# A change to a kernel

A Trainium2 kernel in Tile. Each change is traced through the code before it is run; then its result is given, and at the end why.

## The inputs

From the reference program:

~~~python
D_MODEL = 1024
BATCH = 1
SEQ = 512
DEPTH = 2
CHUNK = 64
N_A = DEPTH // 2
N_B = DEPTH - N_A
HGRN_EXPAND = 128
HGRN_HEADS = D_MODEL // 128
HGRN_FDIM = HGRN_HEADS * HGRN_EXPAND
HGRN_VDIM = D_MODEL // HGRN_HEADS
DIFF_HEADS = D_MODEL // 128
DIFF_HEAD_DIM = D_MODEL // DIFF_HEADS // 2
Q_BLOCK = 128
REL_BUCKETS = 32
REL_MAX_DIST = 128
D_FF = 4 * D_MODEL
EPS = 1e-6
NEG_INF = -1e30
DEPTH_2 = 1
MEM_LEN = 256
ATTN_HEADS = 16
ATTN_KV_HEADS = 4
HEAD_DIM = 64
WINDOW = 128
BLOCK = 128
SSD_EXPAND = 2
D_INNER = SSD_EXPAND * D_MODEL
SSD_HEAD_DIM = 64
SSD_HEADS = D_INNER // SSD_HEAD_DIM
SSD_GROUPS = 8
D_STATE = 128
CONV_K = 5
CHUNK_2 = 128
X_HEADS = 4
X_HEAD_DIM = 128
D_FF_2 = 4 * D_MODEL
Q_W = ATTN_HEADS * HEAD_DIM
KV_W = ATTN_KV_HEADS * HEAD_DIM
BC_W = SSD_GROUPS * D_STATE
XBC_W = D_INNER + 2 * BC_W
DT_W = 2 * SSD_HEADS
GATE_W = 2 * D_MODEL
OFF_K = Q_W
OFF_V = OFF_K + KV_W
OFF_Z = OFF_V + KV_W
OFF_XBC = OFF_Z + D_INNER
OFF_DT = OFF_XBC + XBC_W
def setup_inputs(seed=0):
    out = dict(first_inputs(seed))
    for name, value in second_inputs(seed + 1).items():
        if name != "x":
            out[name + "_2"] = value
    return out
def setup_inputs(seed=0):
    import zlib
    import numpy as np
    out = dict(_drawn_inputs(seed))
    spreads = {}
    factors = {'b_norm_pre': 3.893,
     'norm_mix_2': 7.063,
     'attn_sink_2': 8.0,
     'conv_b_2': 8.0,
     'd_skip_2': 8.0,
     'ssd_norm_2': 8.0,
     'norm_cross_2': 8.0,
     'norm_mem_2': 8.0,
     'norm_ffn_2': 4.789,
     'norm_final_2': 2.932}
    for name, (base, spread) in spreads.items():
        noise = np.random.default_rng([zlib.crc32(name.encode()), seed]).standard_normal(out[name].shape)
        drawn = base * np.exp(spread * noise) if base else spread * noise
        out[name] = __import__('jax').numpy.asarray(drawn.astype(out[name].dtype))
    for name, factor in factors.items():
        out[name] = (out[name] * factor).astype(out[name].dtype)
    return out
~~~

## The kernel

This version passes the check below. Parts that the changes do not touch are left out, as marked.

~~~python
import math
from contextlib import ExitStack
import numpy as np
import concourse.bass as bass
import concourse.tile as tile
from concourse import mybir
F32 = mybir.dt.float32
F32R = mybir.dt.float32r
U8 = mybir.dt.uint8
AF = mybir.ActivationFunctionType
ALU = mybir.AluOpType
AX = mybir.AxisListType
PSUM = bass.MemoryType.PSUM
DRAM = bass.MemoryType.DRAM
P = 128
S = 512
D = 1024
NT = 4
EPS = 1e-6
BIG = 1e30
def shape_constants():
    s = np.arange(P)[:, None]
    t = np.arange(P)[None, :]
    ident = np.eye(P, dtype=np.float32)
# ... lines 25 to 52 left out
class Weights:
    def __init__(s, nc, raw_p, spl_p, specs, live, raws):
        s.nc, s.raw_p, s.spl_p, s.specs, s.live, s.raws = nc, raw_p, spl_p, specs, live, raws
        s.half = [(i, j) for i, sp in enumerate(specs) for j in range(s._parts(sp))]
        s.first = []
        n = 0
        for sp in specs:
            s.first.append(n)
            n += s._parts(sp)
        s.first.append(n)
        s.raw, s.hl = {}, {}
        s.n_dma = s.n_spl = s.n_get = 0
# ... lines 65 to 83 left out
    def _split(s, q):
        i, j = s.half[q]
        name, nk, cols = s.specs[i][:3]
        gain = s.specs[i][3] if len(s.specs[i]) > 3 else None
# ... lines 88 to 118 left out
    def get(s, name, hold=None):
        i = s.n_get
        assert s.specs[i][0] == name, (s.specs[i][0], name)
        s.n_get += 1
        s.ahead(i if hold is None else hold)
        assert len(s.hl[i]) == s._parts(s.specs[i]), name
        r = s.hl.pop(i)
        return [(h[:, k], l[:, k]) for h, l in r for k in range(h.shape[1])]
class Work:
    def __init__(s, t, words):
        s.t, s.words = t, words
        s.phase()
# ... lines 131 to 134 left out
    def get(s, tag, words, bufs=1):
        if tag not in s.tags:
            s.tags[tag] = [s.pos, words, bufs, 0]
            s.pos += words * bufs
            assert s.pos <= s.words, (tag, s.pos, s.words)
        e = s.tags[tag]
        assert e[1] == words and e[2] == bufs
        o = e[0] + (e[3] % bufs) * words
        e[3] += 1
        return s.t[:, o:o + words]
# ... lines 145 to 155 left out
def body(ctx, tc, I, out, dbg=None, stop=None):
# ... lines 157 to 163 left out
    sm = pool("sm", 6)
# ... lines 165 to 169 left out
    def PS():
        return ps_s.tile([P, 512], F32, tag="s", name="pss")
# ... lines 172 to 174 left out
    def ig(j):
        specs.append((f"i{j}", 8, [(awin, 0, 2048 + 256 * j, 256)]))
    def fq(h):
        specs.append((f"fq{h}", 8, [(awin, 0, 1024 + 128 * h, 128), (awin, 0, 128 * h, 128)]))
    def gg(j):
        specs.append((f"g{j}", 8, [(awin, 0, 3072 + 256 * j, 256)]))
    def full(name, ap, c0, n=256, gain=None):
        specs.append((name, 8, [(ap, 0, c0, n)], gain))
    def halfk(name, ap, k0, ncol=4):
        for u in range(ncol):
            specs.append((f"{name}{u}", 4, [(ap, k0, 256 * u, 256)]))
    def lastk(name, ap, k0):
        for u in range(4):
            specs.append((f"{name}{u}", 2, [(ap, k0 + u // 2 * 2, 512 * (u % 2), 512)]))
    def mlp_specs(pre, up, down):
        for q in range(4):
            for u in range(4):
                full(f"{pre}up{q}{u}", up, q * 1024 + u * 256)
            if q < 3:
                for u in range(4):
                    specs.append((f"{pre}dn{q}{u}", 8, [(down, q * 8, 256 * u, 256)]))
# ... lines 196 to 209 left out
    for u in range(4):
        full(f"bq{u}", I["b_w_q"][0], 256 * u, gain="b_norm_pre")
        full(f"bk{u}", kvw, 256 * u, gain="kv_norm")
        full(f"bv{u}", kvw, 1024 + 256 * u, gain="kv_norm")
# ... lines 214 to 217 left out
    def sxbc(g):
        full(f"sx{g}", win, OFF_X + 256 * g)
        specs.append((f"sbc{g}", 8, [(win, 0, OFF_X + 2048 + 128 * g, 128), (win, 0, OFF_X + 3072 + 128 * g, 128)]))
    def so3(g):
        for u in range(2):
            specs.append((f"so3{g}{u}", 2, [(wssd, 2 * g, 512 * u, 512)]))
    sxbc(0)
    full("dt", win, OFF_DT, 64)
    for g in range(8):
        full(f"sz{g}", win, OFF_Z + 256 * g)
        if g < 7:
            sxbc(g + 1)
        else:
            so3(6)
        if g in (2, 4, 6):
            halfk(f"so{g // 2 - 1}", wssd, 4 * (g // 2 - 1))
    so3(7)
    full("gk", win, OFF_K); full("gv", win, OFF_V)
    for u in range(4):
        full(f"gq{u}", win, 256 * u)
        full(f"gb{u}", win, OFF_G + 1024 + 256 * u)
    for u in range(4):
# ... lines 240 to 252 stand in the diff
    XTh = fix.tile([P, 8, S], F32R, name="XTh")
    XTl = fix.tile([P, 8, S], F32R, name="XTl")
    UAh = fix.tile([P, 4, S], F32R, name="UAh")
    UAl = fix.tile([P, 4, S], F32R, name="UAl")
    ident = const.tile([P, P], F32, name="ident")
    mhalf = const.tile([P, 4], F32, name="mhalf")
    nc.gpsimd.memset(mhalf, -0.5)
    one = const.tile([P, 1], F32, name="one")
    nc.vector.memset(one, 1.0)
    eps = const.tile([P, 1], F32, name="eps")
    nc.scalar.activation(out=eps, in_=one, func=AF.Sqrt)
    nc.vector.memset(eps, EPS)
# ... lines 265 to 267 left out
    nc.sync.dma_start(ident, I["c_ident"])
    WT.load(1)
    load_x(1)
    WT.load(1)
    load_x(2)
    load_x(3)
    WT.ahead(0)
# ... lines 275 to 278 left out
    st = {}
    def open_b():
        st["ctx"] = ExitStack()
        bp = st["ctx"].enter_context(tc.tile_pool(name="bp", bufs=1))
        ev = st["ctx"].enter_context(tc.tile_pool(name="ev", bufs=2))
        st["UBh"] = bp.tile([P, 4, S], F32R, name="UBh")
        st["UBl"] = bp.tile([P, 4, S], F32R, name="UBl")
        st["GP"] = bp.tile([P, D], F32, name="GP")
        st["ev"] = ev
        open_wk()
    def open_wk(rounded=0):
        if "wctx" in st:
# ... lines 291 to 297 stand in the diff
            return [r[:, i:i + 512] for i in range(0, rounded, 512)]
    def close_b():
        st.pop("wctx").close()
        st["ctx"].close()
    open_b()
    ctx.callback(close_b)
    g_first = st["GP"]
    nc.gpsimd.dma_start(g_first, dr(I["a_norm_pre"], 0, [[0, P], [1, D]]))
    def uk(k):
        if k < 4:
            return UAh[:, k], UAl[:, k]
        return st["UBh"][:, k - 4], st["UBl"][:, k - 4]
    def xk(k):
        return XTh[:, k], XTl[:, k]
    def mm3(ps, a, b, first, last):
        nc.tensor.matmul(ps, a[0], b[0], start=first, stop=False)
        nc.tensor.matmul(ps, a[0], b[1], start=False, stop=False)
        nc.tensor.matmul(ps, a[1], b[0], start=False, stop=last)
    def split(dst, src, scale=None):
        hi, lo = dst
        if scale is None:
            nc.scalar.activation(out=hi, in_=src, func=AF.Copy)
            nc.vector.tensor_tensor(out=lo, in0=src, in1=hi.bitcast(F32), op=ALU.subtract)
        else:
            nc.scalar.activation(out=hi, in_=src, func=AF.Copy, scale=scale)
            nc.vector.scalar_tensor_tensor(out=lo, in0=src, scalar=scale, in1=hi.bitcast(F32), op0=ALU.mult, op1=ALU.subtract)
    def split_q(hd, ps):
        for m in range(2):
            r, o = slice(64 * m, 64 * m + 64), slice(64 - 64 * m, 128 - 64 * m)
            q = uk(hd)[m]
            nc.scalar.activation(out=q[r], in_=ps[r], func=AF.Copy, scale=-0.125)
            nc.vector.scalar_tensor_tensor(out=q[o], in0=ps[r], scalar=-0.125, in1=q[r].bitcast(F32), op0=ALU.mult, op1=ALU.subtract)
    def rstd(ss, n, width, k=""):
        sd = sm.tile([P, 8], F32, tag="sd" + k, name="sd")[:, :width]
        nc.scalar.activation(out=sd, in_=ss, func=AF.Sqrt, scale=1.0 / n, bias=eps)
        r = sm.tile([P, 8], F32, tag="rr" + k, name="rr")[:, :width]
        nc.vector.reciprocal(out=r, in_=sd)
# ... lines 335 to 337 left out
    def norm_places(first, n):
        top = st["wk"].top
        st["junk"], st["ag"] = top(1024, first), top(1024, first + 1)
        ys = [top(1024, first + 2 + i) for i in range(n)]
        st["i"] = 0
        def y():
            st["i"] += 1
            i = st["i"] % (n + 2)
            return ys[i] if i < n else ev_y()
        st["y"] = y
    def inv_sqrt(x, width):
        r = sm.tile([P, 8], F32, tag="rr", name="rr")[:, :width]
        nc.gpsimd.tensor_tensor(out=r, in0=x, in1=mhalf[:, :width], op=ALU.pow)
# ... lines 351 to 354 left out
    def ssq(src, k=""):
        ss = sm.tile([P, 8], F32, tag="ss" + k, name="ss")[:, :1]
        nc.scalar.activation(out=st["junk"], in_=src, func=AF.Square, accum_out=ss)
        return ss
    def gains(*aps):
        out = []
        for i, ap in enumerate(aps):
            g = st["wk"].top(1024, i)
            nc.gpsimd.dma_start(g, dr(ap, 0, [[0, P], [1, D]]))
            out.append(g)
        return out
    def norm_T(t, src, gain, dst):
        r = rstd(ssq(src), D, 1)
        y = st["y"]()
        if gain is None:
            nc.vector.tensor_scalar(out=y, in0=src, scalar1=r, scalar2=None, op0=ALU.mult)
        else:
            nc.vector.scalar_tensor_tensor(out=y, in0=src, scalar=r, in1=gain, op0=ALU.mult, op1=ALU.mult)
        for kb in range(2):
            ps = PS()
            for j in range(4):
                k = kb * 4 + j
                nc.tensor.transpose(ps[:, j * P:(j + 1) * P], y[:, k * P:(k + 1) * P], ident)
            dh, dl = dst(kb)
            tk = slice(t * P, (t + 1) * P)
            split((dh[:, :, tk], dl[:, :, tk]), ps.rearrange("p (k n) -> p k n", k=4))
    def XB(kb):
        return XTh[:, 4 * kb:4 * kb + 4], XTl[:, 4 * kb:4 * kb + 4]
    def feat(w, src, evac, n_k=8, width=S):
        for n in range(2):
            ps = PM()
            for k in range(n_k):
                wh, wl = w[k]
                c = slice(n * P, (n + 1) * P)
                mm3(ps[:, :width], (wh[:, c], wl[:, c]), src(k), k == 0, k == n_k - 1)
            evac(n, ps[:, :width])
    def feat_first(ws, src, evacs):
        pss = [[(PM if i == 0 else PS)() for n in range(2)] for i, _ in enumerate(ws)]
        for hf in range(2):
            for w, pp in zip(ws, pss):
                for n in range(2):
                    for k in range(8):
                        wh, wl = w[k]
                        c = slice(n * P, (n + 1) * P)
                        xh, xl = src(k)
                        tk = slice(hf * 256, (hf + 1) * 256)
                        mm3(pp[n][:, tk], (wh[:, c], wl[:, c]), (xh[:, tk], xl[:, tk]), k == 0, k == 7)
        for pp, ev in zip(pss, evacs):
            for n in range(2):
                ev(n, pp[n])
    def tok(w, src, evac, n_k=8, tiles=NT):
        for t in range(0, tiles, 2):
            ps = PM()
            for j in range(2):
                o = ps[:, j * 256:(j + 1) * 256]
                tk = slice((t + j) * P, (t + j + 1) * P)
                for k in range(n_k):
                    xh, xl = src(k)
                    mm3(o, (xh[:, tk], xl[:, tk]), w[k], k == 0, k == n_k - 1)
            evac(slice(t, t + 2), ps.rearrange("p (a b) -> p a b", a=2))
    def last_rows(name, src, evac, done):
        i0 = WT.n_get
        ws = [WT.get(f"{name}{u}", hold=i0) for u in range(4)]
        for t in range(NT):
            tk = slice(t * P, (t + 1) * P)
            for up in range(2):
                ps = PM()
                for k in range(4):
                    xh, xl = src(k)
                    mm3(ps, (xh[:, tk], xl[:, tk]), ws[k // 2 * 2 + up][k % 2], k == 0, k == 3)
                evac(t, up, ps)
# ... lines 426 to 432 stand in the diff
        nc.scalar.dma_start(st["GP"], dr(ap, 0, [[0, P], [1, D]]))
    def post_norm(t):
        ag = st["ag"]
        for c in (slice(0, 512), slice(512, 1024)):
            nc.gpsimd.tensor_tensor(out=ag[:, c], in0=acc[:, t, c], in1=st["GP"][:, c], op=ALU.mult)
        r = rstd(ssq(acc[:, t], "p"), D, 1, "p")
        nc.vector.scalar_tensor_tensor(out=h[:, t], in0=ag, scalar=r, in1=h[:, t], op0=ALU.mult, op1=ALU.add)
    def dump(name, ap, t):
        if name in dbg:
            nc.sync.dma_start(dbg[name][t * P:(t + 1) * P, :], ap)
    def mlp(pre, post, after):
        wk = st["wk"]
        wk.phase()
        first = {}
        def up_evac(u):
            def f(n, ps):
# ... lines 449 to 453 left out
                split(uk(i), sq)
            return f
        for q in range(4):
            us = 0
            if q == 0:
                i0 = WT.n_get
                ws = [WT.get(f"{pre}up00"), WT.get(f"{pre}up01", hold=i0)]
                feat_first(ws, xk, [up_evac(0), up_evac(1)])
                us = 2
            for u in range(us, 4):
                feat(WT.get(f"{pre}up{q}{u}"), xk, up_evac(u))
            if q < 3:
                for u in range(4):
                    def ev(t, ps, u=u, q=q):
                        if post:
                            add_to(acc[:, t, u * 256:(u + 1) * 256], ps, q == 0)
                        else:
                            add_to(h[:, t, u * 256:(u + 1) * 256], ps, False)
                    tok(WT.get(f"{pre}dn{q}{u}"), uk, ev)
            else:
                dst = acc if post else h
                for u in range(4):
                    tok(WT.get(f"{pre}dn3a{u}"), uk,
                        lambda t, ps, u=u: add_to(dst[:, t, u * 256:(u + 1) * 256], ps, False), n_k=4)
                last_rows(f"{pre}dn3b", lambda k: uk(k + 4),
                          lambda t, up, ps: add_to(dst[:, t, up * 512:(up + 1) * 512], ps, False), after)
    norm_places(0, 2)
# ... lines 481 to 487 stand in the diff
    o = 0
    for nm, i, n in rows:
        src = I[nm] if i is None else I[nm][i]
        nc.gpsimd.dma_start(ROWS[o:o + n], src.rearrange("(k p) -> k p", p=P))
        col[nm] = o
        o += n
    COL = const.tile([P, n_rows], F32, name="COL")
    WT.gain = lambda nm, k: COL[:, col[nm] + k:col[nm] + k + 1]
    ps = PS()
    nc.tensor.transpose(ps[:, :n_rows], ROWS, ident[:n_rows, :n_rows])
    nc.scalar.activation(out=COL, in_=ps[:, :n_rows], func=AF.Copy)
    y = st["ev"].tile([P, D], F32, tag="y", name="y")
    nc.gpsimd.dma_start(y, I["c_masks"].rearrange("p a b -> p (a b)"))
    nc.vector.tensor_copy(out=masks, in_=y.rearrange("p (a b) -> p a b", a=8))
    wk = st["wk"]
# ... lines 503 to 506 left out
    nc.scalar.activation(out=e_, in_=e_, func=AF.Exp)
    nc.vector.reciprocal(out=p_, in_=e_)
# ... lines 509 to 511 left out
    def tables():
# ... lines 513 to 520 left out
        for i in range(2):
# ... lines 522 to 528 left out
            ps = PS()
            nc.tensor.transpose(ps[:, :n], y[:n, :P], ident[:n, :n])
            nc.scalar.activation(out=CW[:, i * 96:(i + 1) * 96], in_=ps[:, :n], func=AF.Copy)
# ... lines 532 to 535 left out
        nc.scalar.activation(out=Aneg, in_=Aneg, func=AF.Exp)
# ... lines 537 to 546 left out
        for i in range(2):
            nc.vector.scalar_tensor_tensor(out=y[:, 256:320], in0=y[:, i * 128:i * 128 + 64], scalar=1.0, in1=y[:, i * 128 + 64:i * 128 + 128],
                                           op0=ALU.mult, op1=ALU.mult, accum_out=lam4[:, i:i + 1])
        nc.scalar.activation(out=lam4[:, 0:2], in_=lam4[:, 0:2], func=AF.Exp)
# ... lines 551 to 560 left out
        for c0, c1 in ((0, 512), (512, 640)):
            ps = PS()
            nc.tensor.matmul(ps[:16, :c1 - c0], y[:32, 640:656], y[:32, c0:c1], start=True, stop=True)
            nc.scalar.activation(out=y2[:16, c0:c1], in_=ps[:16, :c1 - c0], func=AF.Copy)
# ... lines 565 to 575 left out
    def hgrn_head(hd, Z, G):
        j, vo = hd // 2, (hd % 2) * P
        v, sg = hgrn_v(j)[:, :, vo:vo + P], hgrn_g(j)[:, :, vo:vo + P]
        F, H = Z[:, 0:512], Z[:, 512:1024]
        PT = wk.get("PT", 512, 2) if hd % 4 < 2 else st["GP"][:, (hd % 2) * 512:(hd % 2 + 1) * 512]
        PT4 = PT.rearrange("p (c l) -> p c l", c=4)
        def scores(b=0):
            ps = PS()
            for c in range(4):
                if b < 32:
                    tk = slice(c * P, (c + 1) * P)
                    nc.tensor.matmul(ps[:, tk], H[:, tk], F[:, tk], start=True, stop=True)
# ... lines 588 to 592 left out
        def take(b, li, ps):
            if b < 32:
                sel = [[P, 4], [2 * b, 64 // b], [1, b]]
                nc.vector.copy_predicated(vw(PT, b, sel), vw(masks, li * P + b, [[0, 4]] + sel[1:]), vw(ps, b, sel))
            else:
                for s0 in range(0, P, 2 * b):
                    r, t = slice(s0, s0 + b), slice(s0 + b, s0 + 2 * b)
                    nc.scalar.activation(out=PT4[r, :, t], in_=ps.rearrange("p (c l) -> p c l", c=4)[r, :, t], func=AF.Copy)
        ps = scores()
        yield
        nc.vector.tensor_tensor(out=PT4, in0=ps.rearrange("p (c l) -> p c l", c=4), in1=vw(ident, 0, [[0, 4], [1, P]]), op=ALU.mult)
# ... lines 604 to 606 left out
        for li, b in enumerate((1, 2, 4, 8, 16, 32, 64, 128)):
# ... lines 608 to 610 left out
            else:
                psf = PS()
# ... lines 613 to 635 left out
        po = PS()
# ... lines 637 to 651 left out
        pt = PS()
# ... lines 653 to 665 left out
    before = []
    for j in range(4):
        heads = []
        for hh in range(2):
            hd = 2 * j + hh
# ... lines 671 to 688 left out
        before = heads
# ... lines 690 to 714 left out
    KP = open_wk(6144)
    wk = st["wk"]
# ... lines 717 to 719 left out
    def diff_head(hd, k, v, place):
        qs, (khs, kl) = uk(hd), k
        Gm = []
        for m in range(2):
# ... lines 724 to 726 left out
            Gm.append(G)
        po = PS()
        se = sm.tile([P, 8], F32, tag="se", name="se")[:, :4]
        mns = [sm.tile([P, 8], F32, tag="mn", name="mn", bufs=10) for i in range(NT)]
        ees = {}
        def weights(i):
            L, mn = (i + 1) * P, mns[i]
            pss = [PS() for m in range(2)]
            for m in range(2):
                r0 = slice(64 * m, 64 * m + 64)
# ... lines 737 to 740 left out
            for m in range(2):
                e = ee[m][:, :L]
                nc.vector.tensor_tensor_reduce(out=e, in0=pss[m][:, :L], in1=Gm[m][:, 384 - i * P:512], scale=1.0,
                                               scalar=3e38, op0=ALU.add, op1=ALU.min, accum_out=mn[:, m:m + 1])
                nc.scalar.activation(out=e, in_=e, func=AF.Exp, scale=-1.0, bias=mn[:, m:m + 1], accum_out=mn[:, 2 + m:3 + m])
            nc.vector.reciprocal(out=mn[:, 4:5], in_=mn[:, 3:4])
            nc.vector.scalar_tensor_tensor(out=mn[:, 5:6], in0=mn[:, 2:3], scalar=mlam, in1=mn[:, 4:5], op0=ALU.mult, op1=ALU.mult)
            nc.vector.scalar_tensor_tensor(out=se[:, i:i + 1], in0=mn[:, 2:3], scalar=EPS, in1=mn[:, 2:3], op0=ALU.mult, op1=ALU.mult)
        def values(i):
            L, ee = (i + 1) * P, ees[i]
            nc.vector.scalar_tensor_tensor(out=ee[0][:, :L], in0=ee[1][:, :L], scalar=mns[i][:, 5:6], in1=ee[0][:, :L],
                                           op0=ALU.mult, op1=ALU.add)
            pt = PS()
            for j in range(i + 1):
                nc.tensor.transpose(pt[:, j * P:(j + 1) * P], ee[0][:, j * P:(j + 1) * P], ident)
            PT = wk.get("PT", 512, 2)
            nc.scalar.activation(out=PT[:, :L], in_=pt[:, :L], func=AF.Copy)
            for j in range(i + 1):
                nc.tensor.matmul(po[:, i * P:(i + 1) * P], PT[:, j * P:(j + 1) * P], v[j], start=j == 0, stop=j == i)
        def finish():
            y, y2 = place()
            ss = sm.tile([P, 8], F32, tag="ss", name="ss")[:, :4]
            nc.scalar.activation(out=y, in_=po, func=AF.Square)
            nc.vector.tensor_reduce(out=ss, in_=y.rearrange("p (t n) -> p t n", t=4), axis=AX.X, op=ALU.add)
            nc.vector.scalar_tensor_tensor(out=ss, in0=ss, scalar=1.0 / P, in1=se, op0=ALU.mult, op1=ALU.add)
            r = inv_sqrt(ss, 4)
            for t in range(NT):
                nc.vector.tensor_scalar(out=y2[:, t * P:(t + 1) * P], in0=po[:, t * P:(t + 1) * P], scalar1=r[:, t:t + 1],
                                        scalar2=None, op0=ALU.mult)
            pt = PS()
            for t in range(NT):
                nc.tensor.transpose(pt[:, t * P:(t + 1) * P], y2[:, t * P:(t + 1) * P], ident)
            split(uk(hd), pt, subc)
        return weights, values, finish
    def diff_k(j):
        kp = KP[j % 2 * 6:j % 2 * 6 + 6]
        return [(kp[3 * n:3 * n + 2], kp[3 * n + 2]) for n in range(2)]
    def k_evac(j):
        def f(n, ps):
            khs, kl = diff_k(j)[n]
            for m in range(2):
                r = slice(64 * m, 64 * m + 64)
                for r1 in (r, slice(64 - 64 * m, 128 - 64 * m)):
                    nc.scalar.activation(out=khs[m][r1], in_=ps[r], func=AF.Copy)
                nc.vector.tensor_tensor(out=kl[r], in0=ps[r], in1=khs[m][r].bitcast(F32), op=ALU.subtract)
        return f
    def diff_v(j):
        if j % 2:
            return [st["GP"][:, t * 256:(t + 1) * 256] for t in range(NT)]
        return [acc[:, t // 2, t % 2 * 256:t % 2 * 256 + 256] for t in range(NT)]
    def v_evac(j):
        def f(t, ps):
            for i in range(2):
                nc.scalar.activation(out=diff_v(j)[t.start + i], in_=ps[:, i], func=AF.Copy)
# ... lines 795 to 803 left out
    ws = [WT.get("bq0"), WT.get("bk0", hold=WT.n_get - 1)]
    feat_first(ws, xk, [bq_evac(0), k_evac(0)])
    tok(WT.get("bv0"), xk, v_evac(0))
    heads = []
    AHEAD, DELAY = 3, 3
    for k in range(8 * NT + AHEAD + DELAY):
        if AHEAD <= k < 8 * NT + AHEAD:
            hv, iv = divmod(k - AHEAD, NT)
            heads[hv][1](iv)
        q = k - AHEAD - DELAY
        if q >= 0 and q % NT == NT - 1:
            heads[q // NT][2]()
        if k < 8 * NT:
            hd, i = divmod(k, NT)
            if i == 0:
                j = hd // 2
                heads.append(diff_head(hd, diff_k(j)[hd % 2], [a[:, hd % 2 * P:(hd % 2 + 1) * P] for a in diff_v(j)], place))
            heads[hd][0](i)
        j = k // 8 + 1
        if j < 4:
            if k % 8 == 2:
                feat(WT.get(f"bq{j}"), xk, bq_evac(j))
            if k % 8 == 4:
                feat(WT.get(f"bk{j}"), xk, k_evac(j))
            if k % 8 == 6:
                tok(WT.get(f"bv{j}"), xk, v_evac(j))
    for u in range(4):
        tok(WT.get(f"boa{u}"), uk, lambda t, ps: add_to(acc[:, t, u * 256:(u + 1) * 256], ps, True), n_k=4)
    open_wk()
    gn = gains(I["mlp_norm_pre"][1])
    norm_places(1, 3)
    def after2(t):
# ... lines 836 to 839 left out
        norm_T(t, h[:, t], gn[0], XB)
    last_rows("bob", lambda k: uk(k + 4), lambda t, up, ps: add_to(acc[:, t, up * 512:(up + 1) * 512], ps, False), after2)
    load_gp(I["mlp_norm_post"][1])
    if stop == "diff":
        return
    def after3(t):
        post_norm(t)
        dump("h3", h[:, t], t)
        norm_T(t, h[:, t], gn[0], XB)
    gn = gains(I["norm_mix_2"][0])
    norm_places(1, 2)
    mlp("m1", True, after3)
    if stop == "mlp1":
# ... lines 853 to 859 stand in the diff
        return wk.get(tag, 256).rearrange("p (c h) -> p c h", c=4)
    dtk, nb, dec, wst, ea = (tok64(n) for n in ("dtk", "nb", "dec", "wst", "ea"))
    dlt = wk.get("dlt", 128).rearrange("p (c h) -> p c h", c=4)
    aD = drp.tile([64, 512], F32, name="aD")
    def dt_stage():
        w = WT.get("dt")
        ps = PM()
        for k in range(8):
            mm3(ps[:64], w[k], xk(k), k == 0, k == 7)
        xa, xb = wk.get("x", 1024, 2), wk.get("x", 1024, 2)
        s1, s2, s3, onesr = xa[:64, 0:512], xa[:64, 512:1024], xb[:64, 0:512], xb[:64, 512:1024]
        nc.scalar.activation(out=s1, in_=ps[:64], func=AF.Abs, bias=dtb)
        nc.scalar.activation(out=s1, in_=s1, func=AF.Exp, scale=-1.0)
        nc.scalar.activation(out=s1, in_=s1, func=AF.Ln, bias=one[:64])
        nc.scalar.activation(out=s2, in_=ps[:64], func=AF.Relu, bias=dtb)
# ... lines 875 to 877 left out
        for c in range(4):
            tk = slice(c * P, (c + 1) * P)
            nc.vector.tensor_tensor_scan(out=s3[:, tk], data0=onesr[:, tk], data1=s2[:, tk], initial=0.0, op0=ALU.mult, op1=ALU.add)
        bw = slice(32, 64)
        for c in range(4):
            tk = slice(c * P, (c + 1) * P)
            tot1 = sm.tile([P, 8], F32, tag="ss", name="tot1")[:, :1]
            nc.vector.tensor_copy(out=tot1[bw], in_=s3[bw, c * P + P - 1:c * P + P])
            nc.vector.scalar_tensor_tensor(out=s3[bw, tk], in0=s3[bw, tk], scalar=tot1[bw], in1=s2[bw, tk],
# ... lines 887 to 890 left out
        ps = PS()
        for c in range(4):
            tk = slice(c * P, (c + 1) * P)
            nc.tensor.transpose(ps[:, c * 64:(c + 1) * 64], s1[:, tk], ident[:64, :64])
            nc.tensor.transpose(ps[:, 256 + c * 64:256 + (c + 1) * 64], s3[:, tk], ident[:64, :64])
        nc.scalar.activation(out=dtk, in_=ps[:, 0:256].rearrange("p (c h) -> p c h", c=4), func=AF.Copy)
        atk = wk.get("z", 1024, 2)[:, 0:256].rearrange("p (c h) -> p c h", c=4)
        nc.scalar.activation(out=atk, in_=ps[:, 256:512].rearrange("p (c h) -> p c h", c=4), func=AF.Copy)
# ... lines 899 to 904 left out
        ps = PS()
# ... lines 906 to 910 left out
        nc.scalar.activation(out=dec, in_=pst, func=AF.Exp)
        nc.vector.tensor_tensor(out=wst, in0=pst, in1=atk, op=ALU.subtract)
        nc.scalar.activation(out=wst, in_=wst, func=AF.Exp)
        nc.vector.tensor_tensor(out=wst, in0=wst, in1=dtk, op=ALU.mult)
        nc.scalar.activation(out=ea, in_=atk, func=AF.Exp)
    def conv(dst, ps, ct):
        cw = lambda j: CW[:, j * 32 + ct:j * 32 + ct + 1]
        nc.scalar.activation(out=dst, in_=ps, func=AF.Identity, scale=cw(2), bias=cw(5))
        for j in (0, 1, 3, 4):
            d = j - 2
            o0, o1 = max(0, -d), S - max(0, d)
            nc.vector.scalar_tensor_tensor(out=dst[:, o0:o1], in0=ps[:, o0 + d:o1 + d], scalar=cw(j), in1=dst[:, o0:o1],
                                           op0=ALU.mult, op1=ALU.add)
        nc.scalar.activation(out=dst, in_=dst, func=AF.Silu)
# ... lines 925 to 927 left out
    class Group:
        def __init__(s, g):
            s.g, s.hs = g, 4 * g
        def feats(s):
# ... lines 932 to 934 left out
            ex = lambda n, ps: conv(s.xs[n], ps, 2 * g + n)
            eb = lambda n, ps: conv((s.Bf, s.Cf)[n], ps, 16 + 8 * n + g)
            if g == 0:
                ws = [WT.get("sx0"), WT.get("sbc0", hold=WT.n_get - 1)]
                feat_first(ws, xk, [ex, eb])
            else:
                feat(WT.get(f"sx{g}"), xk, ex)
                feat(WT.get(f"sbc{g}"), xk, eb)
        def gate(s):
            s.z = wk.get("z", 1024, 2).rearrange("p (c n) -> p c n", c=4)
            tok(WT.get(f"sz{s.g}"), xk, lambda t, ps: nc.scalar.activation(out=s.z[:, t], in_=ps, func=AF.Silu))
        def turn(s):
            s.x = wk.get("x", 1024, 2).rearrange("p (c n) -> p c n", c=4)
            s.Bt = wk.get("Bt", 512).rearrange("p (c n) -> p c n", c=4)
            for c in range(4):
                tk = slice(c * P, (c + 1) * P)
                ps = PS()
                for n in range(2):
                    nc.tensor.transpose(ps[:, n * P:(n + 1) * P], s.xs[n][:, tk], ident)
                nc.tensor.transpose(ps[:, 256:384], s.Bf[:, tk], ident)
                nc.scalar.activation(out=s.x[:, c], in_=ps[:, 0:256], func=AF.Copy)
                nc.scalar.activation(out=s.Bt[:, c], in_=ps[:, 256:384], func=AF.Copy)
        def step(s, di, c, prev):
# ... lines 958 to 960 left out
            ps = PS()
            nc.tensor.matmul(ps[:, 0:256], s.Bt[:, c], xw, start=True, stop=True)
            S_ = wk.get(f"S{di}", 256, 3)
            if prev is None:
                nc.scalar.activation(out=S_, in_=ps[:, 0:256], func=AF.Copy)
            else:
                for q in range(4):
                    sl = slice(q * 64, (q + 1) * 64)
# ... lines 969 to 971 left out
        def decays(s, c):
# ... lines 973 to 978 left out
            for q in range(4):
                nc.scalar.activation(out=T[:, q], in_=T[:, q], func=AF.Exp, bias=nb[:, c, hs + q:hs + q + 1])
            nc.vector.tensor_tensor(out=T, in0=T, in1=vw(s.cb, c * P, [[0, 4], [1, P]]), op=ALU.mult)
        def first(s):
            hs = s.hs
            s.ab = {}
            s.cb = PS()
            cbd = sm.tile([P, 8], F32, tag="cbd", name="cbd")
            for c in range(4):
                tk = slice(c * P, (c + 1) * P)
# ... lines 989 to 1003 left out
        def second(s):
            hs = s.hs
            s.ss = sm.tile([P, 8], F32, tag="ss", name="ss")[:, :4]
            for c in range(4):
                tk = slice(c * P, (c + 1) * P)
# ... lines 1009 to 1028 left out
        def third(s):
            z, g = s.z, s.g
            r = rstd4(s.ss, 256)
            pts = [PS(), PS()]
# ... lines 1033 to 1041 left out
    def ssd_out_group(g):
        for u in range(2):
            w = WT.get(f"so3{g}{u}")
            for t in range(NT):
                ps = PM()
                tk = slice(t * P, (t + 1) * P)
                for k in range(2):
                    uh, ul = uk((2 * g + k) % 4)
                    mm3(ps, (uh[:, tk], ul[:, tk]), w[k], k == 0, k == 1)
# ... lines 1051 to 1054 left out
    G[0].turn()
    for g in range(8):
# ... lines 1057 to 1065 left out
        if g < 7:
            G[g + 1].turn()
# ... lines 1068 to 1073 left out
    wk = st["wk"]
    if stop == "ssd":
        return
    KP = open_wk(4096)
    wk = st["wk"]
    k_hl = [KP[0:4], KP[4:8]]
    def gk_evac(n, ps):
        for m in range(2):
            r, o = slice(64 * m, 64 * m + 64), slice(64 - 64 * m, 128 - 64 * m)
            kh, kl = (k_hl[x][2 * n + m] for x in range(2))
            for r1 in (r, o):
                nc.scalar.activation(out=kh[r1], in_=ps[r], func=AF.Copy)
                nc.vector.tensor_tensor(out=kl[r1], in0=ps[r], in1=kh[r].bitcast(F32), op=ALU.subtract)
    feat(WT.get("gk"), xk, gk_evac)
    v = st["GP"].rearrange("p (t n) -> p t n", t=NT)
    tok(WT.get("gv"), xk, lambda t, ps: nc.scalar.activation(out=v[:, t], in_=ps, func=AF.Copy))
    pos = {}
    class Head:
        def __init__(s, hq):
            s.hq, s.i, s.p, s.kv = hq, hq // 2, hq % 2, hq // 4
            s.A = wk.get("A", 384, 2)
            nc.vector.tensor_scalar(out=s.A, in0=band, scalar1=float(2.0 ** (-0.5 * (hq + 1))), scalar2=None, op0=ALU.mult)
            s.mn = sm.tile([P, 16], F32, tag="mg", name="mg")
            s.es = []
        def weights(s, n):
            hq, mn = s.hq, s.mn
# ... lines 1100 to 1102 left out
            ps = PS()
            for x in range(2):
                nc.tensor.matmul(ps[:, :wd], uk(s.i)[s.p][:, n * P:(n + 1) * P], k_hl[x][s.kv][:, lo * P:hi * P],
                                 start=x == 0, stop=x == 1)
            e = wk.get(f"e{wd}", wd, 4)
            nc.vector.tensor_tensor_reduce(out=e, in0=ps[:, :wd], in1=s.A[:, bo:bo + wd], scale=1.0,
                                           scalar=nsink[:, hq:hq + 1], op0=ALU.add, op1=ALU.min, accum_out=mn[:, n:n + 1])
            nc.scalar.activation(out=e, in_=e, func=AF.Exp, scale=-1.0, bias=mn[:, n:n + 1], accum_out=mn[:, 4 + n:5 + n])
            s.es.append((e, lo, hi))
            if n == 3:
                nc.scalar.activation(out=mn[:, 8:12], in_=mn[:, 0:4], func=AF.Exp, bias=sink[:, hq:hq + 1])
                nc.vector.tensor_tensor(out=mn[:, 8:12], in0=mn[:, 8:12], in1=mn[:, 4:8], op=ALU.add)
                nc.vector.reciprocal(out=mn[:, 12:16], in_=mn[:, 8:12])
        def values(s, n):
            if s.p == 0 and n == 0:
                pos[s.i] = PS()
            po, r0 = pos[s.i], slice(64 * s.p, 64 * s.p + 64)
            e, lo, hi = s.es[n]
            wd = (hi - lo) * P
            nc.vector.tensor_scalar(out=e, in0=e, scalar1=s.mn[:, 12 + n:13 + n], scalar2=None, op0=ALU.mult)
            pt = PS()
            for j in range(hi - lo):
                nc.tensor.transpose(pt[:, j * P:(j + 1) * P], e[:, j * P:(j + 1) * P], ident)
            PT = wk.get("PT", 384, 2)
            nc.scalar.activation(out=PT[:, :wd], in_=pt[:, :wd], func=AF.Copy)
            for j in range(hi - lo):
                nc.tensor.matmul(po[r0, n * P:(n + 1) * P], v[:, lo + j, s.kv * 64:(s.kv + 1) * 64], PT[:, j * P:(j + 1) * P],
                                 start=j == 0, stop=j == hi - lo - 1)
            if s.p == 1 and n == 3:
                split(uk(s.i), po)
    def gate_b(u):
        def gb_evac(t, ps):
            y = ev_y()[:, :512].rearrange("p (a b) -> p a b", a=2)
            nc.scalar.activation(out=y, in_=ps, func=AF.Tanh, scale=0.5)
            a = acc[:, t, u * 256:(u + 1) * 256]
            nc.vector.scalar_tensor_tensor(out=a, in0=y, scalar=1.0, in1=a, op0=ALU.add, op1=ALU.mult)
        tok(WT.get(f"gb{u}"), xk, gb_evac)
    heads = []
    for hq in range(18):
        u = hq // 4
        if hq % 4 == 0 and u < 4:
            feat(WT.get(f"gq{u}"), xk, lambda n, ps: split_q(2 * u + n, ps))
        if hq < 16:
            heads.append(Head(hq))
        for n in range(4):
            if hq >= 2:
                heads[hq - 2].values(n)
            if hq < 16:
                heads[hq].weights(n)
# ... lines 1152 to 1155 left out
    for u in range(4):
        tok(WT.get(f"ga{u}"), xk,
            lambda t, ps: nc.scalar.activation(out=ta[:, t, u * 256:(u + 1) * 256], in_=ps, func=AF.Tanh, scale=0.5))
# ... lines 1159 to 1163 left out
        a = acc[:, t, c0:c0 + n]
        nc.vector.tensor_tensor(out=a, in0=a, in1=y, op=ALU.add)
    for u in range(4):
        tok(WT.get(f"gaa{u}"), uk, lambda t, ps: gate_add(t, u * 256, 256, ps), n_k=4)
    def after_gate(t):
        dump("merged", acc[:, t], t)
        for kb in range(2):
            ps = PS()
            for j in range(4):
                k = kb * 4 + j
                nc.tensor.transpose(ps[:, j * P:(j + 1) * P], acc[:, t, k * P:(k + 1) * P], ident)
            tk = slice(t * P, (t + 1) * P)
# ... lines 1176 to 1237 stand in the diff
        dump("h5", h[:, t], t)
        norm_T(t, h[:, t], gn[0], XB)
    last_rows("xo", uk, lambda t, up, ps: add_to(h[:, t, up * 512:(up + 1) * 512], ps, False), after5)
    load_gp(I["norm_final_2"])
    if stop == "cross":
        return
    def after6(t):
        r = rstd(ssq(h[:, t]), D, 1)
        y = st["y"]()
        nc.vector.scalar_tensor_tensor(out=y, in0=h[:, t], scalar=r, in1=st["GP"], op0=ALU.mult, op1=ALU.mult)
        nc.sync.dma_start(out[0, t * P:(t + 1) * P, :], y)
    norm_places(0, 3)
    mlp("m2", False, after6)
def kernel_body(tc, I, out, dbg=None, stop=None):
    with ExitStack() as ctx:
        body(ctx, tc, I, out, dbg, stop)
_INS = ['x', 'a_norm_pre', 'a_norm_post', 'a_w_in', 'a_lb', 'a_gate_norm', 'a_w_out', 'kv_norm', 'w_kv', 'b_norm_pre',
        'b_norm_post', 'b_w_q', 'b_lambda', 'b_subln', 'b_w_out', 'rel_bias', 'mlp_norm_pre', 'mlp_norm_post', 'mlp_w_up',
        'mlp_w_down', 'mem_2', 'norm_mix_2', 'w_in_2', 'attn_sink_2', 'conv_w_2', 'conv_b_2', 'dt_bias_2', 'a_log_2',
        'd_skip_2', 'ssd_norm_2', 'w_attn_branch_2', 'w_ssd_branch_2', 'w_out_2', 'norm_cross_2', 'norm_mem_2', 'w_xq_2',
        'w_xkv_2', 'w_xo_2', 'norm_ffn_2', 'w_up_2', 'w_down_2', 'norm_final_2']
# ... lines 1259 to 1264 left out
    arrays, I = {}, {}
    for n, a in host.items():
        arrays[f"in_{n}_dram"] = a
        I[n] = nc.dram_tensor(f"in_{n}_dram", a.shape, mybir.dt.from_np(a.dtype), kind="ExternalInput").ap()
# ... lines 1269 to 1273 left out
~~~

## The check

Each version is built for the chip and then run in the instruction-level simulator with its race detector on. The run must end, and the outputs must be finite and agree with the reference within bounds. A version can fail by a data race, a semaphore race, a deadlock, NaN or inf, wrong values, a read of memory that it has not written, or a refusal by the build. The simulator fills memory that was never written with NaN and refuses most reads of bytes that still belong to an earlier tile. Tile gives a tile its slot at its first write; tiles of one tag take their slots in the order in which the code first writes them, while other ready work may be reordered; a deadlock over slots is found when the kernel is built. The race detector takes semaphore waits and drains, with what follows from them, as order. Queue order serves between TensorE's matmuls and transposes, except in the row-tile case below; on another engine it does not order a compute instruction's write after an earlier compute instruction's read, whatever the distance. It also counts as data races, when nothing orders them, two engines on one PSUM bank and 32-partition quadrant, reads included; two matmuls from different row tiles of one tiling mode into one bank and quadrant; and two Pool instructions in which different Q7 cores both read or both write the same 16 partitions, the cores being counted from each operand's start partition. A wait on an engine's compute instruction covers its earlier compute instructions. Most reads of SBUF or PSUM bytes last written under another tensor's name are refused, padding included.

## Change 1, to the kernel above

~~~diff
--- before.py
+++ after.py
@@ -240,13 +240,16 @@
         full(f"ga{u}", win, OFF_G + 256 * u)
     halfk("gaa", I["w_attn_branch_2"][0], 0); lastk("gab", I["w_attn_branch_2"][0], 4)
     halfk("woa", I["w_out_2"][0], 0); lastk("wob", I["w_out_2"][0], 4)
-    full("xk0", I["w_xkv_2"][0], 0); full("xk1", I["w_xkv_2"][0], 256)
-    full("xv0", I["w_xkv_2"][0], 512); full("xv1", I["w_xkv_2"][0], 768)
-    full("xq0", I["w_xq_2"][0], 0); full("xq1", I["w_xq_2"][0], 256)
+    for u in range(2):
+        full(f"xk{u}", I["w_xkv_2"][0], 256 * u, gain="norm_mem_2")
+    for u in range(2):
+        full(f"xq{u}", I["w_xq_2"][0], 256 * u, gain="norm_cross_2")
+    for u in range(2):
+        full(f"xv{u}", I["w_xkv_2"][0], 512 + 256 * u, gain="norm_mem_2")
     lastk("xo", I["w_xo_2"][0], 0)
     mlp_specs("m2", I["w_up_2"][0], I["w_down_2"][0])
     WT = Weights(nc, raw_p, spl_p, specs, 6, 3)
-    WT.on_pool = {"m0up00", "m0up01", "m1up00", "m1up01", "sx0", "sbc0", "xq0", "xq1", "m2up00", "m2up01"}
+    WT.on_pool = {"m0up00", "m0up01", "m1up00", "m1up01", "sx0", "sbc0", "m2up00", "m2up01"}
     h = fix.tile([P, NT, D], F32, name="h")
     ACC = fix.tile([P, NT * D], F32, name="ACC")
     acc = ACC.rearrange("p (t d) -> p t d", t=NT)
@@ -291,7 +294,7 @@
             st["wctx"].close()
         st["wctx"] = ExitStack()
         wp = st["wctx"].enter_context(tc.tile_pool(name="wp", bufs=1))
-        n = 8448 - rounded
+        n = 8432 - rounded
         st["wk"] = Work(wp.tile([P, n], F32, name="WK"), n)
         if rounded:
             r = wp.tile([P, rounded], F32R, name="WR")
@@ -426,7 +429,7 @@
             done(t)
     def add_to(dst, ps, first):
         if first:
-            nc.vector.tensor_copy(out=dst, in_=ps)
+            nc.scalar.activation(out=dst, in_=ps, func=AF.Copy)
         else:
             nc.vector.tensor_tensor(out=dst, in0=ps, in1=dst, op=ALU.add)
     def load_gp(ap):
@@ -481,7 +484,7 @@
     for t in range(NT):
         norm_T(t, h[:, t], g_first, XB)
     rows = [("a_lb", 0, 8), ("a_gate_norm", 0, 1), ("b_subln", 0, 1), ("ssd_norm_2", 0, 16), ("b_norm_pre", 0, 8),
-            ("kv_norm", None, 8)]
+            ("kv_norm", None, 8), ("norm_mem_2", 0, 8), ("norm_cross_2", 0, 8)]
     col = {}
     n_rows = sum(r[2] for r in rows)
     ROWS = st["ev"].tile([P, D], F32, tag="y", name="y")[:n_rows, :P]
@@ -853,7 +856,7 @@
         return
     close_b()
     st["ctx"] = ExitStack()
-    SW = 15616
+    SW = 15600
     wk = Work(st["ctx"].enter_context(tc.tile_pool(name="sp", bufs=1)).tile([P, SW], F32, name="WS"), SW)
     st["wk"] = wk
     def tok64(tag):
@@ -1176,62 +1179,72 @@
             ks = slice(kb * 4, kb * 4 + 4)
             split((XTh[:, ks, tk], XTl[:, ks, tk]), ps.rearrange("p (k n) -> p k n", k=4), 0.5)
     last_rows("gab", lambda k: uk(k + 4), lambda t, up, ps: gate_add(t, up * 512, 512, ps), after_gate)
-    open_wk()
+    KP = open_wk(2048)
     wk = st["wk"]
-    gm = gains(I["norm_mem_2"][0], I["norm_cross_2"][0])
-    norm_places(2, 2)
+    norm_places(0, 3)
     mh = st["UBh"].rearrange("p a b -> p (a b)").rearrange("p (k n) -> p k n", k=8)
     ml = st["UBl"].rearrange("p a b -> p (a b)").rearrange("p (k n) -> p k n", k=8)
     mk = lambda k: (mh[:, k], ml[:, k])
     for mt in range(2):
-        mem = wk.get("mem", 1024, 1)
+        mem = st["GP"]
         nc.gpsimd.dma_start(mem, I["mem_2"][0, mt * P:(mt + 1) * P, :])
-        norm_T(mt, mem, gm[0], lambda kb: (mh[:, 4 * kb:4 * kb + 4], ml[:, 4 * kb:4 * kb + 4]))
-    KX = wk.get("KX", 1024).rearrange("p (h m) -> p h m", h=4)
-    VX = wk.get("VX", 1024).rearrange("p (m n) -> p m n", m=2)
+        norm_T(mt, mem, None, lambda kb: (mh[:, 4 * kb:4 * kb + 4], ml[:, 4 * kb:4 * kb + 4]))
     for u in range(4):
         tok(WT.get(f"woa{u}"), xk, lambda t, ps: add_to(h[:, t, u * 256:(u + 1) * 256], ps, False), n_k=4)
     def after4(t):
         dump("h4", h[:, t], t)
-        norm_T(t, h[:, t], gm[1], XB)
+        norm_T(t, h[:, t], None, XB)
     last_rows("wob", lambda k: xk(k + 4), lambda t, up, ps: add_to(h[:, t, up * 512:(up + 1) * 512], ps, False), after4)
+    KX = [[KP[2 * x + hd // 2][:, hd % 2 * 256:(hd % 2 + 1) * 256] for x in range(2)] for hd in range(4)]
     for u in range(2):
-        feat(WT.get(f"xk{u}"), mk, lambda n, ps: nc.scalar.activation(out=KX[:, 2 * u + n], in_=ps, func=AF.Copy), width=256)
+        feat(WT.get(f"xk{u}"), mk, lambda n, ps: split(KX[2 * u + n], ps), width=256)
+    if stop == "mix":
+        return
+    VX = wk.get("VX", 1024).rearrange("p (m n) -> p m n", m=2)
+    class Cross:
+        def __init__(s, hd):
+            s.hd = hd
+            s.e = wk.get("ex", 1024, 4).rearrange("p (t m) -> p t m", t=4)
+            mn = s.mn = sm.tile([P, 16], F32, tag="mg", name="mg")
+            q, k = uk(hd), KX[hd]
+            for tp in range(2):
+                ps = PS()
+                for j in range(2):
+                    tk = slice((tp * 2 + j) * P, (tp * 2 + j + 1) * P)
+                    mm3(ps[:, j * 256:(j + 1) * 256], (q[0][:, tk], q[1][:, tk]), k, True, True)
+                nc.vector.tensor_reduce(out=mn[:, 2 * tp:2 * tp + 2], in_=ps.rearrange("p (t m) -> p t m", t=2), axis=AX.X, op=ALU.min)
+                for j in range(2):
+                    t = tp * 2 + j
+                    nc.scalar.activation(out=s.e[:, t], in_=ps[:, j * 256:(j + 1) * 256], func=AF.Exp, scale=-1.0, bias=mn[:, t:t + 1],
+                                         accum_out=mn[:, 4 + t:5 + t])
+            nc.vector.reciprocal(out=mn[:, 8:12], in_=mn[:, 4:8])
+            for t in range(4):
+                nc.vector.tensor_scalar(out=s.e[:, t], in0=s.e[:, t], scalar1=mn[:, 8 + t:9 + t], scalar2=None, op0=ALU.mult)
+        def turn(s):
+            s.PT = []
+            for m in range(2):
+                pt = PS()
+                for t in range(4):
+                    nc.tensor.transpose(pt[:, t * P:(t + 1) * P], s.e[:, t, m * P:(m + 1) * P], ident)
+                PT = wk.get("PX", 512, 2)
+                nc.scalar.activation(out=PT, in_=pt, func=AF.Copy)
+                s.PT.append(PT)
+        def values(s):
+            po = PS()
+            for m in range(2):
+                nc.tensor.matmul(po, VX[:, m, s.hd * P:(s.hd + 1) * P], s.PT[m], start=m == 0, stop=m == 1)
+            split(uk(s.hd), po)
+    heads = []
+    for u in range(2):
+        feat(WT.get(f"xq{u}"), xk, lambda n, ps: split(uk(2 * u + n), ps, -(128.0 ** -0.5)))
+        for n in range(2):
+            heads.append(Cross(2 * u + n))
     for u in range(2):
         tok(WT.get(f"xv{u}"), mk, lambda t, ps: nc.scalar.activation(out=VX[:, t, u * 256:(u + 1) * 256], in_=ps, func=AF.Copy),
             tiles=2)
-    if stop == "mix":
-        return
-    QX = wk.get("QX", 2048).rearrange("p (h t) -> p h t", h=4)
-    def xq_evac(u):
-        return lambda n, ps: nc.scalar.activation(out=QX[:, 2 * u + n], in_=ps, func=AF.Copy, scale=-(128.0 ** -0.5))
-    ws = [WT.get("xq0"), WT.get("xq1", hold=WT.n_get - 1)]
-    feat_first(ws, xk, [xq_evac(0), xq_evac(1)])
-    for hd in range(4):
-        e = wk.get("ex", 1024, 1).rearrange("p (t m) -> p t m", t=4)
-        mn = sm.tile([P, 16], F32, tag="mg", name="mg")
-        pts = [PS(), PS()]
-        for tp in range(2):
-            ps = PS()
-            for j in range(2):
-                t = tp * 2 + j
-                nc.tensor.matmul(ps[:, j * 256:(j + 1) * 256], QX[:, hd, t * P:(t + 1) * P], KX[:, hd], start=True, stop=True)
-            nc.vector.tensor_reduce(out=mn[:, 2 * tp:2 * tp + 2], in_=ps.rearrange("p (t m) -> p t m", t=2), axis=AX.X, op=ALU.min)
-            for j in range(2):
-                t = tp * 2 + j
-                nc.scalar.activation(out=e[:, t], in_=ps[:, j * 256:(j + 1) * 256], func=AF.Exp, scale=-1.0, bias=mn[:, t:t + 1],
-                                     accum_out=mn[:, 4 + t:5 + t])
-        nc.vector.reciprocal(out=mn[:, 8:12], in_=mn[:, 4:8])
-        for t in range(4):
-            nc.vector.tensor_scalar(out=e[:, t], in0=e[:, t], scalar1=mn[:, 8 + t:9 + t], scalar2=None, op0=ALU.mult)
-            for m in range(2):
-                nc.tensor.transpose(pts[m][:, t * P:(t + 1) * P], e[:, t, m * P:(m + 1) * P], ident)
-        po = PS()
-        for m in range(2):
-            PT = wk.get("PX", 512, 2)
-            nc.scalar.activation(out=PT, in_=pts[m], func=AF.Copy)
-            nc.tensor.matmul(po, VX[:, m, hd * P:(hd + 1) * P], PT, start=m == 0, stop=m == 1)
-        split(uk(hd), po)
+    for x in heads:
+        x.turn()
+        x.values()
     gn = gains(I["norm_ffn_2"][0])
     norm_places(1, 2)
     def after5(t):
~~~

### Trace

1. Diff in order.
 - Specs: `xk`, `xq`, `xv` get gains; order is xk, xq, xv. `xq0`/`xq1` leave `on_pool`.
 - `open_wk`: 8448 becomes 8432 words.
 - `add_to(first)`: VectorE copy becomes ScalarE Copy.
 - `rows`: 16 more rows, so `ROWS`, `COL` and `col` grow.
 - `SW`: 15616 becomes 15600.
 - Cross part: `open_wk(2048)` gives `KP`; memory goes through `st["GP"]`; `norm_T` gets gain None; `KX` becomes a hi/lo pair in `WR`; `VX` moves; class `Cross` uses tags `ex` (4 bufs), `PX`, `mg`; Q goes to `uk(0..3)`.

2. Does the get order match the specs? Code order is woa0-3, wob0-3, `xk0`, `xk1`, then `xq0`, `xq1` in the `heads` loop, then `xv0`, `xv1`, then `xo0-3`. The specs list xk0, xk1, xq0, xq1, xv0, xv1, xo. The name assertion in `get` holds for each.

3. Gains. `WT.gain` reads `COL[:, col[nm] + k]`. Offsets are a_lb 0, a_gate_norm 8, b_subln 9, ssd_norm_2 10, b_norm_pre 26, kv_norm 34, norm_mem_2 42, norm_cross_2 50; n_rows = 58. Each new row set has 1024/128 = 8 rows. `ROWS[42:50]` and `ROWS[50:58]` are written by DMA before the transpose reads 58 rows with `ident[:58, :58]`. Row k of a weight is channel 128k+p, which is column k of `COL`. RMSNorm times gain times W equals the norm times (gain W), so dropping the gain in `norm_T` is sound: K and V take norm_mem_2, Q takes norm_cross_2. All three use the right name. The body of `_split` is left out, but `bq` and `bk` go through it with the same spec form.

4. Space in bytes per partition. COL was 42*4 = 168, padded to 192; it is now 232, padded to 256: +64. WK falls by 16 words = 64 bytes, and WS by 64. 33728 and 62400 are both multiples of 32, and so are 25536 (6384 words) and 8192 for WR. The net is zero. Do other phases still fit the assertion `s.pos <= s.words`? GQA: 4336 words, with A 768, e256 1024, e384 1536, PT 768 = 4096; it fits. The HGRN, diff and SSD totals include left-out gets and cannot be formed; this stays a small unseen risk.

5. `add_to` with first. `dst` is `acc[:, t, 256 columns]` with t a slice of two, and `ps` is [P, 2, 256]; shapes match. ScalarE may read PSUM and write SBUF. `acc` earlier held diff V, read by TensorE; Tile tracks that as a write after read. The later VectorE add on the same bytes is tracked too. A Copy does not change the fp32 value.

6. Cross work area, 6384 words. `norm_places(0, 3)` takes tops 0 to 4, 5120 words, which start near 1264 if counted from the end. Gets: VX 0..1024, ex 1024..5120, PX 5120..6144; 6144 <= 6384. Do ex and PX trample live tops? The ys and junk are last used in `after4`, which precedes the first `ex` write. All are slices of one tile WK, so ordering follows the ranges and no foreign name arises. VX, which stays live longest, lies below the tops. Later `gains(norm_ffn)` writes top 0 (5360..6384), over PX, after the last head's matmul in code order; PX has no later reader. The old code overlapped as well (7168 words of gets with six tops in 8448), so `top` need not refuse an overlap.

7. `mem = st["GP"]`. GP held `v` for GQA; its last readers are the `values` matmuls, earlier in code. The DMA writes all 1024 columns, `ssq` and `tensor_scalar` read them, then the second trip rewrites them; tracked in one tile. `load_gp(norm_final_2)` comes after. Trip mt=0 writes mh columns 0..127 of each k, mt=1 columns 128..255: the whole [8, 256] view is filled. UB's earlier readers, the `gab` matmuls, come first in code.

8. `KX`. hd=0: KP[0][0:256], KP[2][0:256]; hd=1: the upper halves; hd=2: KP[1], KP[3]; hd=3: their upper halves. No two share bytes, and 2048 words are filled. `split` writes hi by ScalarE and lo by VectorE, both F32R, from `ps[:, :256]`. Each is written under WR before any read.

9. `Cross` scores. Q is split to `uk(2u+n)` = UA slices 0..3, whose last earlier readers are the `gaa` matmuls. For tp=0, j=0, `mm3` starts a group in columns 0..255 and ends it; j=1 then starts in 256..511. The PSUM page of the Trainium skill says a start clears bits and not data, so the finished j=0 sum survives, and j=1's two followers add on their own columns. Operands are F32R on both sides: lhsT [128, 128], rhs [128, 256]. The VectorE minimum and the ScalarE Exp share a bank, and Tile serialises them. With q negated, exp(-ps + min(ps)) = exp(s - max s). Correct softmax.

10. Buffers across heads. Four `Cross` objects take four ex slots, so e is not overwritten before `turn`. mn tiles: four of six slots in `mg`, and each is last read in its constructor. `PX` has two slots; each head uses m=0 and m=1 in `values` at once, then the next head reuses them. `pt` and `po` need fewer simultaneous PS tiles than the removed code's `pts` pair plus `ps` and `po`. No slot cycle appears.

11. `VX` is written by `tok(..., tiles=2)`: u=0 columns 0..255, u=1 columns 256..511, both m. It is read only after both. `values` for hd writes `uk(hd)`; all of that head's score matmuls precede it. For hd=3 likewise. `xo` then reads uk(0..3), all rewritten.

12. m2 now runs in 6384 words instead of 8448. The tops take 5120; the MLP get lines are left out. Even an overlap would only add ordering, since squares are consumed at once and the final gain sits in GP. `after5` uses gn at top 0 with places at tops 1 to 4, which do not overlap.

13. Weighing: the riskiest new access is `ex` over the old norm places, closed by the single WK tile and by `after4` preceding the first `Cross`. No printed line gives a fault; what remains is the hidden total against 16 fewer words. The forecast is a pass.

Verdict before the run: it passes the check (chance of passing: 86 in 100).

### Result

The version passed the check.

## Why change 1 passed

A near version was refused by the build:

~~~text
ValueError: Not enough space for pool "sp" with 61 kb per partition, max_allocated=0 in MemoryType.SB. There was 60.96875 kb per partition left
  Pool allocated at kernel.py:860
  line 1284, in kernel: kernel_body(tc, I, out)
  line 1265, in kernel_body: with ExitStack() as ctx:
~~~

From that version to this one:

~~~diff
--- before.py
+++ after.py
@@ -857,5 +857,5 @@
     close_b()
     st["ctx"] = ExitStack()
-    SW = 15616
+    SW = 15600
     wk = Work(st["ctx"].enter_context(tc.tile_pool(name="sp", bufs=1)).tile([P, SW], F32, name="WS"), SW)
     st["wk"] = wk
~~~

The closest margin is SBUF space. `rows` gains `("norm_mem_2", 0, 8), ("norm_cross_2", 0, 8)`, so `n_rows` goes from 42 to 58 and `COL = const.tile([P, n_rows], F32, name="COL")` from 168 to 232 bytes per partition. With sizes rounded up to 32 bytes, an assumption that fits the figures, that is 192 to 256 bytes, 64 more.

The near version keeps `SW = 15616`: 62464 bytes, the message's 61 kb. The message gives 60.96875 kb left, or 62432 bytes, so it is short by 32 bytes. `SW = 15600` asks for 62400 bytes and leaves 32. Undoing COL's growth would leave 62496, enough for 15616; that agrees with the old kernel passing. The rule, that a pool must fit what remains, comes from the message.

The rewritten cross stage also holds. Each head's `ex` tile has its own of 4 buffers until `turn`. `VX` is complete before `values`. The four `KX` pairs use separate halves of `KP[0]` to `KP[3]`. The gain dropped from `norm_T` returns through `gain="norm_mem_2"` and `gain="norm_cross_2"` on the weights.

On a chip. No chip run of this version is shown, and a pass in the simulator leaves that open.

The trace in hindsight. Step 4 decided it: COL grows by 64 bytes after padding and `WS` shrinks by 64, so the margin stays as it was. It did not form the total; the near message supplies it, 62432 bytes left against 62400 asked. The pass settles step 4's doubt whether left-out gets fit in 15600 and 8432 words, and step 12's about `mlp` in 6384 words. Step 3 rested on the left-out body of `_split`, step 6 on that of `top`, and step 12 on left-out `mlp` lines.

To carry over. When a change adds columns to a constant tile that stays allocated, add its padded growth to every later large pool and compare in bytes, because the pool here had only 32 bytes to spare.
